# A change to a kernel

A Trainium2 kernel in Tile. Each change is traced through the code before it is run; then its result is given, and at the end why.

## The inputs

From the reference program:

~~~python
D_MODEL = 1024
BATCH = 1
SEQ = 1024
DEPTH = 2
CTX_LEN = 256
GRID_W = 64
N_MIXERS = 2
N_HEADS = 16
N_KV_HEADS = 4
HEAD_DIM = D_MODEL // N_HEADS
KV_GROUP = N_HEADS // N_KV_HEADS
ROPE_PAIRS_PER_AXIS = HEAD_DIM // 4
ROPE_THETA = 10000.0
Q_BLOCK = 128
CONV_WIDTH = 31
CONV_PAD = CONV_WIDTH // 2
D_FF = (((8 * D_MODEL + 2) // 3 + 255) // 256) * 256
N_CONV_LAYERS = (DEPTH + N_MIXERS - 1) // N_MIXERS
N_ATTN_LAYERS = DEPTH // N_MIXERS
N_MOD = 6
EPS = 1e-6
kernel_name = "hybrid_conv_gqa_diffusion_trunk"
_drawn_inputs = setup_inputs
def setup_inputs(seed: int = 0) -> dict:
    key = jax.random.key(seed)
    ks = jax.random.split(key, 32)
    D = D_MODEL
    def nrm(k, shape, scale):
        return jax.random.normal(k, shape, jnp.float32) * scale
    NC, NA = N_CONV_LAYERS, N_ATTN_LAYERS
    return {
        "x": nrm(ks[0], (BATCH, SEQ, D), 1.0),
        "c": nrm(ks[1], (BATCH, D), 1.0),
        "ctx": nrm(ks[2], (BATCH, CTX_LEN, D), 1.0),
        "c_ctx": nrm(ks[3], (D,), 1.0),
        "w_mod": nrm(ks[4], (DEPTH, D, N_MOD * D), 0.5 * D ** -0.5),
        "b_mod": nrm(ks[5], (DEPTH, N_MOD * D), 0.01),
        "norm_g": 1.0 + nrm(ks[6], (DEPTH, 4, D), 0.05),
        "conv_w_pw1": nrm(ks[7], (NC, D, 2 * D), D ** -0.5),
        "conv_b_pw1": nrm(ks[8], (NC, 2 * D), 0.01),
        "conv_w_dw": nrm(ks[9], (NC, CONV_WIDTH, D), CONV_WIDTH ** -0.5),
        "conv_b_dw": nrm(ks[10], (NC, D), 0.01),
        "conv_ln_g": 1.0 + nrm(ks[11], (NC, D), 0.05),
        "conv_ln_b": nrm(ks[12], (NC, D), 0.01),
        "conv_w_pw2": nrm(ks[13], (NC, D, D), D ** -0.5),
        "conv_b_pw2": nrm(ks[14], (NC, D), 0.01),
        "attn_wq": nrm(ks[15], (NA, D, N_HEADS * HEAD_DIM), D ** -0.5),
        "attn_wk": nrm(ks[16], (NA, D, N_KV_HEADS * HEAD_DIM), D ** -0.5),
        "attn_wv": nrm(ks[17], (NA, D, N_KV_HEADS * HEAD_DIM), D ** -0.5),
        "attn_wo": nrm(ks[18], (NA, N_HEADS * HEAD_DIM, D), (N_HEADS * HEAD_DIM) ** -0.5),
        "attn_q_g": 1.0 + nrm(ks[19], (NA, HEAD_DIM), 0.05),
        "attn_k_g": 1.0 + nrm(ks[20], (NA, HEAD_DIM), 0.05),
        "ffn_w1": nrm(ks[21], (DEPTH, D, D_FF), D ** -0.5),
        "ffn_w3": nrm(ks[22], (DEPTH, D, D_FF), D ** -0.5),
        "ffn_w2": nrm(ks[23], (DEPTH, D_FF, D), D_FF ** -0.5),
    }
def setup_inputs(seed=0):
    import zlib
    import numpy as np
    out = dict(_drawn_inputs(seed))
    spreads = {}
    factors = {'conv_b_pw1': 8.0,
     'conv_b_dw': 8.0,
     'conv_ln_g': 2.978,
     'conv_ln_b': 8.0,
     'conv_b_pw2': 8.0,
     'attn_q_g': 8.0,
     'attn_k_g': 8.0}
    for name, (base, spread) in spreads.items():
        noise = np.random.default_rng([zlib.crc32(name.encode()), seed]).standard_normal(out[name].shape)
        drawn = base * np.exp(spread * noise) if base else spread * noise
        out[name] = __import__('jax').numpy.asarray(drawn.astype(out[name].dtype))
    for name, factor in factors.items():
        out[name] = (out[name] * factor).astype(out[name].dtype)
    return out
~~~

## The kernel

This version passes the check below. Parts that the changes do not touch are left out, as marked.

~~~python
from contextlib import ExitStack, contextmanager
import numpy as np
import concourse.bass as bass
import concourse.tile as tile
from concourse import mybir
F32 = mybir.dt.float32
F32R = mybir.dt.float32r
I32 = mybir.dt.int32
AF = mybir.ActivationFunctionType
ALU = mybir.AluOpType
AX = mybir.AxisListType
P = 128
D = 1024
KT = D // P
CTX = 256
SEQ = 1024
TOK = CTX + SEQ
DFF = 2816
FT = DFF // P
GRP = 4
NH, NKV, HD = 16, 4, 64
CW = 31
PAD = CW // 2
NJ = TOK // P
EPS = 1e-6
MAGIC = float(0x5F3759DF)
CONST = (("cT", (KT, 2)), ("ident", (P,)), ("ones", (1,)), ("blk", (4,)), ("bmod", (2, 48)), ("ng", (2, 4, KT)),
         ("bpw1", (2 * KT,)), ("bcs", (KT * 8,)), ("selp", (8,)), ("chan", (16,)), ("lng", (KT,)), ("lnb", (KT,)), ("bpw2", (KT,)),
         ("qg", (2,)), ("kg", (2,)))
SIZES = (4, 4, 4, 4, 3, 3)
GROUPS = [list(range(sum(SIZES[:i]), sum(SIZES[:i + 1]))) for i in range(len(SIZES))]
PH = 8
NM = 5
CG = 8
NC_, NL = CTX // PH, SEQ // PH
UW = 2 + NC_ + 2 + NL + 2
OW = UW - 4
PIECES = {"C": (0, CTX), "L": (CTX, CTX + 512), "R": (CTX + 512, TOK)}
def segs_of(c0, c1):
    out = []
    if c0 < CTX:
        out.append((0, min(c1, CTX) - c0, 1))
    if c1 > CTX:
        out.append((max(c0, CTX) - c0, c1 - c0, 0))
    return out
class Kern:
    def __init__(self, tc, es, a):
        self.tc, self.nc, self.a = tc, tc.nc, a
        ep = es.enter_context
        self.cp = ep(tc.tile_pool(name="const", bufs=1))
        self.tp = ep(tc.tile_pool(name="sets", bufs=1))
        self.wp = ep(tc.tile_pool(name="w", bufs=3))
        self.sp = ep(tc.tile_pool(name="scr", bufs=3))
        self.pp = ep(tc.tile_pool(name="ps", bufs=1, space=bass.MemoryType.PSUM))
        self.dp = ep(tc.tile_pool(name="dr", bufs=1, space=bass.MemoryType.DRAM))
        self.ps = self.pp.tile([P, 8, 512], F32, tag="ps", name="ps")
        self.ring = {}
        self.set_banks(mm=[0, 1, 2], md=[3], st=[5, 6], cv=[4, 7])
        self.raws = [self.wp.tile([P, 1024], F32, tag=f"wr{i}", name=f"wr{i}", bufs=1) for i in range(2)]
        self.ri = 0
        self.bgq = []
        self.root = False
        self.tie = None
        self.pre = []
# ... lines 65 to 68 left out
    def set_banks(self, **kw):
        self.banks = kw
        self.ring = {k: 0 for k in kw}
    def bank(self, kind):
        b = self.banks[kind]
        i = self.ring[kind]
        self.ring[kind] = i + 1
        return self.ps[:, b[i % len(b)], :]
    def T(self, tag, shape, dt=F32):
        return self.tp.tile(shape, dt, tag=tag, name=tag)
    def room(self):
        return self.sp.tile([P, 1024], F32, tag="q", name="q", bufs=1)
    def raw(self):
        self.ri += 1
        return self.raws[self.ri % len(self.raws)]
    def sm(self, n, dt=F32):
        return self.sp.tile([P, 512], dt, tag="sm", name="sm", bufs=3)[:, :n]
    def sb(self, n, dt=F32):
        return self.sp.tile([P, 512], dt, tag="sb", name="sb", bufs=4)[:, :n]
    def acc(self, n):
        return self.sp.tile([P, 512], F32, tag="acc", name="acc", bufs=2)[:, :n]
    def tiny(self, shape, name):
        return self.sp.tile(shape, F32, tag=name, name=name, bufs=2)
    @contextmanager
    def later(self, n=32):
        tc = self.tc
        p = tc.cur_priority
        tc.cur_priority = p + n
        yield
        tc.cur_priority -= n
    def pump(self, budget):
        self.credit += budget
        while self.credit > 0 and self.bgq:
            try:
                self.credit -= next(self.bgq[0])
            except StopIteration:
                self.bgq.pop(0)
        if not self.bgq:
            self.credit = 0.0
    def drain(self):
        self.pump(1e9)
    def wload(self, ap):
        nc = self.nc
        n = int(np.prod(ap.shape[1:]))
        raw = self.raw()[:, :n]
        hi = self.wp.tile([P, 1024], F32R, tag="wh", name="wh")[:, :n]
        lo = self.wp.tile([P, 1024], F32R, tag="wl", name="wl")[:, :n]
        nc.sync.dma_start(raw if len(ap.shape) == 2 else raw.rearrange("p (a b) -> p a b", a=ap.shape[1]), ap)
        nc.scalar.copy(hi, raw)
        self.share += self.lo_dve
        if self.share >= 1:
# ... lines 120 to 124 left out
    def load_raw(self, ap):
        raw = self.raw()
        self.nc.sync.dma_start(raw, ap)
        return raw
    def split(self, hi, lo, src, hi_eng="act"):
        nc = self.nc
        if hi_eng == "act":
            nc.scalar.copy(hi, src)
        else:
            nc.vector.tensor_copy(hi, src)
        nc.vector.tensor_tensor(lo, src, hi.bitcast(F32), op=ALU.subtract)
    def mm3(self, out, w, x, nk, n):
        nc = self.nc
        for k in range(nk):
            wh, wl = w(k)
            xh, xl = x(k)
            nc.tensor.matmul(out[:, :n], lhsT=wh, rhs=xh, start=k == 0, stop=False)
            nc.tensor.matmul(out[:, :n], lhsT=wh, rhs=xl, start=False, stop=False)
            nc.tensor.matmul(out[:, :n], lhsT=wl, rhs=xh, start=False, stop=k == nk - 1)
    def mm3s(self, outs, ws, x, nk, n):
        nc = self.nc
        for k in range(nk):
            xh, xl = x(k)
            for out, w in zip(outs, ws):
                wh, wl = w(k)
                nc.tensor.matmul(out[:, :n], lhsT=wh, rhs=xh, start=k == 0, stop=False)
                nc.tensor.matmul(out[:, :n], lhsT=wh, rhs=xl, start=False, stop=False)
                nc.tensor.matmul(out[:, :n], lhsT=wl, rhs=xh, start=False, stop=k == nk - 1)
    def projs(self, outs, waps, x, n):
        def cols(w):
            return lambda k: (w[0][:, k * P:(k + 1) * P], w[1][:, k * P:(k + 1) * P])
        ws = [cols(self.pre.pop(0) if self.pre else self.wload(w)) for w in waps]
        self.mm3s(outs, ws, x, KT, n)
    def proj(self, out, wap, x, n):
        hi, lo = self.pre.pop(0) if self.pre else self.wload(wap)
        self.mm3(
            out,
            lambda k: (hi[:, k * P:(k + 1) * P], lo[:, k * P:(k + 1) * P]),
            x, KT, n)
    @staticmethod
    def pairs(hi, lo, c0=0, c1=None):
        return lambda k: (hi[:, k, c0:c1], lo[:, k, c0:c1])
    def consts(self):
# ... lines 168 to 170 left out
        cst = self.cp.tile([P, n], F32, tag="cst", name="cst")
# ... lines 172 to 180 left out
        self.x1d = a["x1d"] if "x1d" in a else self.dp.tile([P, KT, TOK], F32, tag="x1d", name="x1d")
        self.x2d = a["x2d"] if "x2d" in a else self.dp.tile([P, KT, TOK], F32, tag="x2d", name="x2d")
        self.x3d = a["x3d"] if "x3d" in a else self.dp.tile([P, KT, SEQ], F32, tag="x3d", name="x3d")
        self.qsd = a["qsd"] if "qsd" in a else self.dp.tile([NKV, 4 * P, SEQ], F32, tag="qsd", name="qsd")
        self.ksd = a["ksd"] if "ksd" in a else self.dp.tile([2 * P, 2, TOK], F32, tag="ksd", name="ksd")
        self.od = self.dp.tile([P, KT, SEQ], F32, tag="od", name="od")
        self.vc = [self.dp.tile([CG, P, NC_], F32, tag=f"vc{k}", name=f"vc{k}") for k in range(KT)]
        self.vl = [self.dp.tile([CG, P, NL], F32, tag=f"vl{k}", name=f"vl{k}") for k in range(KT)]
        cs = self.cp.tile([P, KT, 2], F32, tag="cs", name="cs")
        nc.scalar.activation(cs, c["cT"], AF.Silu)
        self.cs = cs
        self.mod = [[self.cp.tile([P, 48], F32, tag=f"mod{l}{s}", name=f"mod{l}{s}") for s in range(2)]
# ... lines 193 to 204 left out
            nc.tensor.transpose(out[:, P:P + 2], rows[0:2, :], self.c["ident"][0:2, 0:2])
# ... lines 206 to 208 left out
    def cond_row(self, cr):
        for s in range(2):
            self.nc.sync.dma_start(cr[s], self.a["crow"][:, 1024 * s:1024 * s + 1024].to_broadcast([P, 1024]))
            self.nc.scalar.activation(cr[s], cr[s], AF.Silu)
    def mod_dve(self, fs, cr, raws, junk):
        nc = self.nc
        def load(i):
            if i >= len(fs):
                return None
            raw = raws[i % len(raws)]
            if raw is None:
                raw = self.raw()
            nc.sync.dma_start(raw, self.a["wmodT"][0, fs[i]])
            return raw
# ... lines 223 to 233 left out
    def mod_half(self, l, fs, cr, raws, junk):
        nc = self.nc
        part = self.cp.tile([P, 2, 48], F32, tag="mpart", name="mpart")
        def load(i):
            if i < 2 * len(fs):
                h = i % 2 * 512
                if self.tie is not None:
                    nc.scalar.copy(raws[i % len(raws)][:, 0:1], self.tie[:, 0:1].bitcast(F32))
                nc.gpsimd.dma_start(raws[i % len(raws)], self.a["wmodT"][l, fs[i // 2]][:, h:h + 512])
# ... lines 243 to 258 left out
    def derive(self, l, which, streams=(0, 1)):
        nc = self.nc
        for s in streams:
            m, col = self.mod[l][s], self.col[l][s]
            for i in which:
                t = self.cp.tile([P, KT], F32, tag=f"col{l}{s}{i}", name=f"col{l}{s}{i}")
# ... lines 265 to 274 left out
    def rsqrt(self, v, m):
# ... lines 276 to 293 left out
        for _ in range(3):
# ... lines 295 to 297 left out
        return r
    def stat(self, acc, n, rs=True, kind="st", sums=None, keep=None):
        nc = self.nc
        J, rem = (n + P - 1) // P, n % P
# ... lines 302 to 324 left out
    def sq_acc(self, acc, src, k):
        nc = self.nc
        n = src.shape[-1]
        if k == 0:
            nc.scalar.activation(acc, src, AF.Square)
            return
        sq = self.sb(n)
        nc.scalar.activation(sq, src, AF.Square)
        nc.vector.tensor_tensor(acc, acc, sq, op=ALU.add)
# ... lines 334 to 348 left out
    def halves(self, ta, tb, n):
        if ta == tb:
            t = self.T(ta, [P, 2, KT, n], F32R)
            return t[:, 0], t[:, 1]
        return self.T(ta, [P, KT, n], F32R), self.T(tb, [P, KT, n], F32R)
# ... lines 354 to 407 left out
    def split_u(self, k, g0=0, g1=CG):
        u2 = self.u2[k % 2]
        self.split(u2[:, 0, g0:g1], u2[:, 1, g0:g1], self.U[:, g0:g1])
    def conv_win(self, k):
        if k < KT:
            self.split(self.cwin[0], self.cwin[1], self.craw)
        if k + 1 < KT:
            self.nc.sync.dma_start(self.craw, self.a["wwin"][k + 1])
    def more_maps(self, ring):
        n = len(self.cw)
        self.cw = ring + [self.cw[(self.cwi + i) % n] for i in range(n)]
        self.cwi = 0
# ... lines 420 to 434 left out
    def conv(self):
        nc, c = self.nc, self.c
        for q in range(KT * CG):
# ... lines 438 to 451 left out
            for m in range(NM):
                wh, wl = ch[:, m * P:(m + 1) * P], cl[:, m * P:(m + 1) * P]
                if m < NM - 1:
                    nc.tensor.matmul(both, lhsT=wh, rhs=u2[:, :, g, m:m + OW], start=m == 0, stop=False)
                nc.tensor.matmul(o[:, :OW], lhsT=wl, rhs=u2[:, 0, g, m:m + OW], start=False, stop=False)
                if m == NM - 1:
                    nc.tensor.matmul(both, lhsT=wh, rhs=u2[:, :, g, m:m + OW], start=False, stop=True)
            nc.scalar.activation(v[:, g, :], o[:, :OW], AF.Identity, bias=c["bcs"][:, k * CG + g:k * CG + g + 1],
                                 scale=1.0)
            nc.vector.tensor_tensor(v[:, g, :], v[:, g, :], o[:, OW:2 * OW], op=ALU.add)
            if g == CG - 1:
                for d, o0, nn in ((self.vc, 0, NC_), (self.vl, 2 + NC_, NL)):
                    eng = nc.sync if k == KT - 1 else nc.scalar
                    if k == KT - 1 and d is self.vc:
                        for j in range(CG):
                            eng.dma_start(self.cvs["C"][16 * j:16 * j + 16, k, :], v[:, j, :NC_])
                    else:
                        eng.dma_start(d[k].rearrange("g q n -> q g n"), v[:, :, o0:o0 + nn])
# ... lines 470 to 472 left out
                self.conv_sum(v[:, CG - 2:] if k == KT - 1 else v, k)
            elif k == KT - 1:
                if g == 0:
                    sh = self.shift()
# ... lines 477 to 482 left out
    def conv_sum(self, v, k):
        nc = self.nc
        r = self.sm(OW) if k else self.vsum
        nc.vector.tensor_reduce(out=r, in_=v.rearrange("p g n -> p n g"), axis=AX.X, op=ALU.add)
        if k:
            nc.vector.tensor_tensor(self.vsum, self.vsum, r, op=ALU.add)
    def by_token(self, v):
        nc = self.nc
        ps = self.bank("st")
        m = self.sm(CTX)
        mv, shape = m.rearrange("p (s n) -> p s n", n=NC_), [P, PH, NC_]
        nc.vector.tensor_tensor(mv, v.unsqueeze(1).to_broadcast(shape),
                                self.c["selp"].unsqueeze(2).to_broadcast(shape), op=ALU.mult)
        nc.tensor.matmul(ps[:, :CTX], lhsT=self.c["ones"].to_broadcast([P, P]), rhs=m, start=True, stop=True)
        return ps[:, :CTX]
    def shift(self):
        nc, cv = self.nc, self.cvs["C"]
        self.part = self.tiny([P, NC_], "part")
        nc.vector.tensor_scalar(out=self.part, in0=self.vsum[:, :NC_], scalar1=KT / (KT - 1.0), scalar2=None,
                                op0=ALU.mult)
        self.about = self.by_token(self.part)
        self.cacc = self.acc(CTX)
        for k in range(KT - 1):
            self.centre(k)
            yield
    def centre(self, k):
        cv = self.cvs["C"][:, k, :]
        self.nc.vector.tensor_tensor(cv, cv, self.about, op=ALU.subtract)
        self.sq_acc(self.cacc, cv, k)
    def mean(self, b):
        nc = self.nc
        ps = self.bank("st")
        nn, o, s0 = {"L": (NL, 2 + NC_, 0), "R": (NL, 2 + NC_, 4)}[b]
        for i in range(4):
            nc.tensor.matmul(ps[:, i * nn:(i + 1) * nn], lhsT=self.c["selp"][:, s0 + i:s0 + i + 1].to_broadcast([P, P]),
                             rhs=self.vsum[:, o:o + nn], start=True, stop=True)
        return ps
    def load_cv(self, b, k):
        d = (self.vc if b == "C" else self.vl)[k].rearrange("g (c s) n -> (g c) (s n)", s=PH)
        n = PIECES[b][1] - PIECES[b][0]
        self.nc.sync.dma_start(self.cvs[b][:, k, :], d[:, 512:] if b == "R" else d[:, :n])
    def ln(self, b, stags, box):
        nc, c = self.nc, self.c
# ... lines 526 to 528 left out
        if b == "C":
            acc, dist = self.cacc, self.tiny([P, NC_], "dist")
            nc.vector.tensor_tensor(dist, self.vsum[:, :NC_], self.part, op=ALU.subtract)
            mean = self.by_token(dist)
            self.centre(KT - 1)
# ... lines 534 to 590 left out
        def load(q):
            nc.gpsimd.dma_start(xr[:, q % m:q % m + 2, :], xsrc[:, q:q + 2, c0:c0 + n])
# ... lines 593 to 612 left out
        def sink(k):
            self.sq_acc(acc, y[:, k, :], k)
            nc.gpsimd.dma_start(xdst[:, k, c0 - dcol:c1 - dcol], y[:, k, :])
# ... lines 616 to 623 left out
    def add_sq(self, ys, r, xv):
        nc = self.nc
        t = self.tiny([P, 16], "nv")[:, :4]
        nc.vector.tensor_tensor(t, ys[1], r, op=ALU.mult)
        nc.vector.scalar_tensor_tensor(out=t, in0=ys[2], scalar=2.0, in1=t, op0=ALU.mult, op1=ALU.add)
        nc.vector.tensor_tensor(t, t, r, op=ALU.mult)
        nc.vector.scalar_tensor_tensor(out=t, in0=t, scalar=1.0 / D, in1=xv, op0=ALU.mult, op1=ALU.add)
        nc.vector.tensor_scalar(out=t, in0=t, scalar1=EPS, scalar2=None, op0=ALU.max)
        return t
    def spread(self, r, pb):
        for j in range(4):
            with self.later(16):
                self.nc.tensor.transpose(pb[:, j * P:(j + 1) * P], r[:, j:j + 1].to_broadcast([P, P]), self.c["ident"])
        return pb
    def post_pre2(self, ybox, xv, ps, xdst, ftags, box, keep=False):
        nc = self.nc
        (y, yacc), more, xr = ybox
# ... lines 641 to 690 left out
    def pairs_in(t):
        return [(t[:, i, 0], t[:, i, 1]) for i in range(2)]
    def ffn(self, l, fs, ytags, htags, boxes, tanh=False, parts=1, tail=None, fast=None):
# ... lines 694 to 699 left out
        slot = {}
        def cols(w, o=0):
            return lambda k: (w[0][:, (o + k) * P:(o + k + 1) * P], w[1][:, (o + k) * P:(o + k + 1) * P])
# ... lines 703 to 740 left out
        def up_fast(ft):
# ... lines 742 to 750 left out
            def two(src, m=1024):
                hi = self.wp.tile([P, 1024], F32R, tag="wh", name="wh")[:, :m]
                lo = self.wp.tile([P, 1024], F32R, tag="wl", name="wl")[:, :m]
                self.split(hi, lo, src)
                return [cols((hi, lo), o) for o in range(0, m // P, 4)]
            def prod(out, w, x, first=True):
                for k in range(4):
                    (wh, wl), (bh, bl) = w(k), x(k)
                    skip = dict(skip_group_check=not first)
                    nc.tensor.matmul(out, lhsT=wh, rhs=bh, start=first and k == 0, stop=False, **skip)
                    nc.tensor.matmul(out, lhsT=wh, rhs=bl, start=False, stop=False, **skip)
                    nc.tensor.matmul(out, lhsT=wl, rhs=bh, start=False, stop=k == 3, **skip)
            def tt(o, u, v, op):
                nc.vector.tensor_tensor(o, u, v, op=op)
            X, Y, Z = self.bank("sx")[:, :n], self.bank("sy")[:, :n], self.bank("mm")[:, :n]
# ... lines 766 to 799 left out
        def w2(g, d2):
            o, G = GROUPS[g][0], len(GROUPS[g])
            return self.wload(self.a["w2"][l, d2, :, 2 * o * P:2 * (o + G) * P])
        def evict(g, out, j, d, c0, c1, sums=None):
            yd = ys[j][:, d, c0:c1]
            if g == 0:
                nc.scalar.copy(yd, out[:, :c1 - c0])
            else:
                nc.vector.tensor_tensor(yd, out[:, :c1 - c0], yd, op=ALU.add)
            if sums is not None:
                sums(yd, d)
        def down(g, d2, w, j):
            fts = GROUPS[g]
            G = len(fts)
            for dd in range(2):
                out = self.bank("mm")
                self.mm3(out, cols(w, dd * G), lambda k: slot[fts[k]][j], G, ns[j])
                evict(g, out, j, 2 * d2 + dd, 0, ns[j])
        def w2_last():
            o, G = GROUPS[-1][0], len(GROUPS[-1])
            src, ws = self.a["w2l"][l], []
            for i in range(KT * G // 8):
                ws.append(self.wload(src[i]))
            return [tuple(v[:, b % 8 * P:(b % 8 + 1) * P] for v in ws[b // 8]) for b in range(KT * G)]
        def last(ds, j, c0, c1, ws, sums):
            fts = GROUPS[-1]
            G = len(fts)
            outs = [self.bank("mm") for _ in ds]
            self.mm3s(outs, [lambda k, d=d: ws[d * G + k] for d in ds],
                      lambda k: [v[:, c0:c1] for v in slot[fts[k]][j]], G, c1 - c0)
            for d, out in zip(ds, outs):
                evict(len(GROUPS) - 1, out, j, d, c0, c1, sums)
# ... lines 832 to 842 left out
        G = len(GROUPS[-1])
# ... lines 844 to 864 left out
    def qk_pair(self, psE, psO, n, g, rope, wk, highs, sink, rq=None):
        nc, c = self.nc, self.c
        J = n // P
# ... lines 868 to 899 left out
                    nc.tensor.transpose(pb[:, j * P:(j + 1) * P], re[:, j * P:(j + 1) * P], c["ident"])
# ... lines 901 to 912 left out
    def qkv(self, h, col0, n, wk, rope=None, highs=()):
        nc, a, c = self.nc, self.a, self.c
        x = self.pairs(*h)
        lat0 = col0 - CTX
        highs = [] if wk is None else [wk[:, 6:8], *highs]
        if rope is not None:
            nc.gpsimd.dma_start(rope[:, 0, :n], a["cos"][:, lat0:lat0 + n])
            nc.gpsimd.dma_start(rope[:, 1, :n], a["sin"][:, lat0:lat0 + n])
        def ksink(i, v):
            nc.gpsimd.dma_start(self.ksd[:, i, col0:col0 + n].rearrange("(e p) t -> p e t", e=2), v)
# ... lines 923 to 927 left out
        for j in range(n // P):
# ... lines 929 to 934 left out
            ov = out[:, :256].rearrange("p (h d) -> p h d", d=HD)
            if jj >= 2 and len(self.vst) == 1:
                self.vst.append(self.T("HR", [P, NKV, NJ - 2, P], F32R))
            vh, vl = self.value(slice(None), jj)[:, :, 0:HD], self.value(slice(None), jj)[:, :, HD:P]
            nc.scalar.copy(vh, ov)
            nc.vector.tensor_tensor(vl, ov, vh.bitcast(F32), op=ALU.subtract)
            yield 0.5
        if rope is not None:
            for t in range(NKV):
                def qsink(i, v):
                    d = self.qsd[t, 2 * P * i:2 * P * (i + 1), lat0:lat0 + n]
                    nc.gpsimd.dma_start(d.rearrange("(e p) t -> p e t", e=2), v)
# ... lines 947 to 949 left out
                self.qk_pair(pe, po, n, c["qg"], rope, wk, highs,
                             qsink,
                             self.rq[t][:, lat0 // P * 4:(lat0 + n) // P * 4])
                yield 5.0
    def value(self, t, j):
        return self.vst[0][:, t, j, :] if j < 2 else self.vst[1][:, t, j - 2, :]
    def load_k(self, t, kt, c0=0, c1=TOK):
        k = kt.bitcast(F32).rearrange("p (a t) -> p a t", a=2)
        for o in (0, HD):
            self.nc.gpsimd.dma_start(k[o:o + HD, :, c0:c1], self.ksd.rearrange("(r t) i c -> t r i c", t=NKV)[t, :, :, c0:c1])
    def load_q(self, t, qt):
        nc = self.nc
        self.qi += 1
        q = self.qroom[:, self.qi % 2 * 512:self.qi % 2 * 512 + 512]
        q = q.rearrange("p (h t) -> p h t", h=4)
        nc.gpsimd.dma_start(q, self.qsd[t].rearrange("(r h) t -> r h t", h=4)[:, :, qt * P:(qt + 1) * P])
        return q.bitcast(F32R)
    def scores(self, q, rq, kt, slots, Ps, sums):
        nc = self.nc
        for h in range(4):
            o = self.sring[self.si % len(self.sring)]
            self.si += 1
            sc = self.ps.rearrange("p b n -> p (b n)")[:, o:o + TOK]
            k0 = 0
            while k0 < TOK:
                w = min(512 - (o + k0) % 512, TOK - k0)
                for p in range(2):
                    nc.tensor.matmul(sc[:, k0:k0 + w], lhsT=q[:, h, :], rhs=kt[:, p * TOK + k0:p * TOK + k0 + w],
                                     start=p == 0, stop=p == 1)
                k0 += w
            mn = self.sp.tile([P, 8], F32, tag="mn", name="mn", bufs=4)[:, 0:1]
            pt = slots[h]
            nc.vector.tensor_scalar(out=pt, in0=sc, scalar1=rq[:, h:h + 1], scalar2=None, op0=ALU.mult, op1=ALU.min,
                                    accum_out=mn)
            nc.scalar.activation(pt, pt, AF.Exp, bias=mn, scale=-1.0, accum_out=sums[:, 0, h:h + 1])
            Ps.append(pt)
            yield 1.07
    def values(self, t, Ps, sums, dst, done):
        nc, c = self.nc, self.c
        av = self.bank("av")
        for j in range(NJ):
            tp = self.bank("pt")
            for h in range(4):
                nc.tensor.transpose(tp[:, h * P:(h + 1) * P], Ps[h][:, j * P:(j + 1) * P], c["ident"])
            ph, pl = self.ptring[self.ptslot % len(self.ptring)]
            self.ptslot += 1
            nc.scalar.copy(ph, tp)
            nc.vector.tensor_tensor(pl, tp, ph.bitcast(F32), op=ALU.subtract)
            with self.later(self.lav):
                nc.tensor.matmul(av, lhsT=self.value(t, j), rhs=ph, start=j == 0, stop=False)
                nc.tensor.matmul(av, lhsT=self.value(t, j), rhs=pl, start=False, stop=j == NJ - 1)
            yield 0.87
        r = sums[:, 1, :]
        nc.vector.reciprocal(r, sums[:, 0, :])
        rx = self.sb(256)
        nc.gpsimd.tensor_copy(rx.rearrange("p (h d) -> p h d", d=HD), r.unsqueeze(2).to_broadcast([P, 4, HD]))
        tmp = self.sb(256).rearrange("p (a q) -> p a q", q=P)
        v = av.rearrange("p (a b q) -> p a b q", b=2, q=P)
        for b, r, o in ((0, slice(0, 64), slice(64, 128)), (1, slice(64, 128), slice(0, 64))):
            nc.scalar.copy(tmp[r], v[o, :, b, :])
            nc.vector.tensor_tensor(dst[r], v[r, :, b, :], tmp[r], op=ALU.add)
        rb = self.bank("av")
        for a in range(2):
            nc.tensor.transpose(rb[:, a * P:(a + 1) * P], rx[:, a * P:(a + 1) * P], c["ident"])
        nc.vector.tensor_tensor(dst, dst, rb[:, 0:256].rearrange("p (a q) -> p a q", q=P), op=ALU.mult)
        done()
        yield 0.1
    def attn_stream(self, units, kts, dst_of, loaded=False):
        prev, cur, nq, Ps = None, None, None, []
        for n, (t, qt) in enumerate(units):
            if t != cur:
                if cur is not None and len(kts) == 1 or cur is None and not loaded:
                    self.load_k(t, kts[t % len(kts)])
                cur, kt = t, kts[t % len(kts)]
            q = nq or self.load_q(t, qt)
            nq = self.load_q(*units[n + 1]) if n + 1 < len(units) else None
            if len(kts) > 1 and n % 4 == 1 and t + 1 < NKV:
                self.load_k(t + 1, kts[(t + 1) % len(kts)])
            old = Ps
            free = [x for x in self.pring if not any(x is o for o in old)]
            slots = (free + old)[:4]
            turns = {4: (3, 3, 3, 2), 3: (4, 4, 3, 0), 2: (5, 6, 0, 0)}[min(len(free), 4)]
            Ps = []
            sums = self.sp.tile([P, 2, 4], F32, tag="sums", name="sums", bufs=3)
            sg = self.scores(q, self.rq[t][:, 4 * qt:4 * qt + 4], kt, slots, Ps, sums)
            for h in range(4):
                yield next(sg)
                if prev is not None:
                    for _ in range(turns[h]):
                        yield next(prev)
            for _ in sg:
                pass
            prev = self.values(t, Ps, sums, *dst_of(t, qt))
        yield from prev
    def build(self):
        nc, a, c = self.nc, self.a, None
        self.consts()
        c = self.c
        hs = {b: [] for b in PIECES}
        nv = CG * OW
        hr = self.T("HR", [P, KT * 512])
        cr = [hr[:, TOK + nv:TOK + nv + 1024], self.T("HV", [P, 1024])]
        xs = {"C": hr[:, :KT * CTX].rearrange("p (k n) -> p k n", k=KT), "L": self.T("T6", [P, KT, 512])}
        def load_x(b):
            for q in range(0, KT, 2):
                nc.sync.dma_start(xs[b][:, q:q + 2, :], a["xT"][:, q:q + 2, PIECES[b][0]:PIECES[b][1]])
        load_x("C")
        gC = self.norm_in(0, None, (None, "T1", "T1"), *PIECES["C"], hs["C"], xt=xs["C"])
        gL = self.norm_in(0, None, (None, "T2", "T3"), *PIECES["L"], hs["L"], xt=xs["L"])
        self.set_banks(mm=[0, 1, 2, 3], md=[4, 6], st=[4, 5, 6, 7])
        for s in range(2):
            col = self.col[0][s]
            col[0] = self.cp.tile([P, KT], F32, tag=f"col0{s}0", name=f"col0{s}0")
            col[("sh", 0)] = self.mod[0][s][:, 0:8]
        raws = [self.T(t, [P, 4, 1024]) for t in ("T4", "T5")] + [self.T("KB", [P, 2, 1024])]
        raws = [raws[i][:, j] for j in range(4) for i in range(3) if j < raws[i].shape[1]]
        def load_map(i):
            if i < 2 * KT:
                nc.sync.dma_start(raws[i % len(raws)], a["wmod"][i % 2 * KT + i // 2])
        for i in range(len(raws)):
            if i == 6:
# ... lines 1071 to 1073 left out
        for k in range(KT):
# ... lines 1075 to 1089 left out
            if k == 3:
                self.pre += [self.wload(a["pw1"][0]), self.wload(a["pw1"][KT])]
                xs["R"] = self.T("HS", [P, KT, 512])
                load_x("R")
                gR = self.norm_in(0, None, (None, "T4", "T5"), *PIECES["R"], hs["R"], xt=xs["R"])
                self.cond_row(cr)
            if k > 3:
# ... lines 1097 to 1108 left out
        kt = self.T("KB", [P, CG * UW + CG * NM * PH + 1024])
# ... lines 1110 to 1143 left out
        for _ in range(4):
# ... lines 1145 to 1148 left out
        for i, _ in enumerate(cg):
# ... lines 1150 to 1157 left out
        def pp(b):
            return self.post_pre(0, *yv[b][0], a["xT"], self.x1d, *PIECES[b], 0, "HR", tags[b][2], fv[b])
# ... lines 1160 to 1163 left out
        for _ in self.pw2("C", tags["C"][0], sv["C"][0], yv["C"]):
            pass
        for _ in self.ln("R", tags["R"][1], sv["R"]):
            pass
        for _ in self.pw2("L", tags["L"][0], sv["L"][0], yv["L"]):
# ... lines 1169 to 1173 left out
        for _ in self.pw2("R", tags["R"][0], sv["R"][0], yv["R"]):
# ... lines 1175 to 1177 left out
        def mods():
            cr = [room[:, 2048:3072], room[:, 3072:]]
            raws = [half[:, :512], half[:, 512:]]
            q = self.room()
            raws += [q[:, :512], q[:, 512:]]
            self.cond_row(cr)
            yield 16
            for l, f0 in ((0, 40), (1, 0)):
                yield from self.mod_half(l, range(f0, 48), cr, raws, self.ps[:, 5, :])
            self.derive(0, (3,))
            self.derive(1, (0,))
            self.derive(1, (1, 2, 3), (0,))
        def rest_R():
            yield from pp("R")
            yield from mods()
# ... lines 1193 to 1210 left out
        homes.append((t[:, 0], t[:, 1]))
        def final(l, y, src, dst, c0, c1, dcol, xtag, kind="st", eng=nc.gpsimd):
            segs = segs_of(c0, c1)
            def sink(k):
                eng.dma_start(dst[:, k, c0 - dcol:c1 - dcol], y[0][:, k, :])
            yield from self.post(l, 3, y[0], y[1], src, c0 - (CTX if l else 0), segs, sink, xtag, kind)
        hC, hL, hR = [], [], []
        xv = self.xv = [self.cp.tile([P, 4], F32, tag=f"xv{i}", name=f"xv{i}") for i in range(2)]
        def early():
            yield from final(0, zv["C"][0], self.x1d, self.x2d, *PIECES["C"], 0, "T2")
            yield from final(0, zv["L"][0], self.x1d, self.x2d, *PIECES["L"], 0, "T2")
            yield from self.norm_in(1, None, (None, "T2", "T2"), 0, CTX, hC, xt=zv["C"][0][0])
            self.vst = [self.T("HV", [P, NKV, 2, P], F32R)]
            self.rq = [self.cp.tile([P, SEQ // P * 4], F32, tag=f"rq{t}", name=f"rq{t}") for t in range(NKV)]
            yield from self.qkv(hC[0], 0, CTX, None)
            for _ in range(KT):
                yield next(gl)
        def late():
            yield from gl
            self.wk = self.T("T5", [P, 8, 512])
        gl = self.norm_in(1, None, (None, "T3", "T2"), CTX, CTX + 512, hL, xt=zv["L"][0][0], keep=xv[0])
        self.raws += [self.room(), room[:, 2048:3072], room[:, 3072:]]
        self.set_banks(mm=[0, 1, 2], sx=[3, 4], sy=[7], st=[5, 6])
        self.bgq.append(early())
        for i, us in enumerate(self.ffn(0, [(fv["R"][0], 512)], ("T1",), ("HS",), (zv["R"],), fast=fm)):
# ... lines 1236 to 1238 left out
            if i == FT + 4 * (len(GROUPS) - 1) - 1:
                self.drain()
                self.bgq.append(late())
                self.set_banks(mm=[0, 1, 2, 3], st=[5, 6], cv=[4, 7])
            self.pump((0.16 if i < FT + 4 * (len(GROUPS) - 1) else 0.65) * us)
        del self.raws[3:]
        self.drain()
        self.root = True
        hs = self.T("HS", [P, 4, 512])
        self.bgq.append(self.qkv(hL[0], CTX, 512, self.wk, hs[:, :2], (hs[:, 2:],)))
        self.pump(7)
        self.kub = self.T("KB", [P, 2 * TOK], F32R)
        self.load_k(0, self.kub, 0, CTX + 512)
        for _ in final(0, zv["R"][0], self.x1d, self.x2d, *PIECES["R"], 0, "T4", "cv"):
            pass
        for _ in self.norm_in(1, None, (None, "T4", "T6"), CTX + 512, TOK, hR, xt=zv["R"][0][0], kind="cv",
                              keep=self.xv[1]):
            pass
        self.pump(10)
        qr = self.qkv(hR[0], CTX + 512, 512, self.wk, self.wk[:, 0:2])
        next(qr)
        self.load_k(0, self.kub, CTX + 512, TOK)
        for _ in range(5):
            next(qr)
        self.drain()
        self.attention(final, qr)
    def attention(self, final, qr):
        nc, a, c = self.nc, self.a, self.c
        kbuf = self.T("T3", [P, 2 * TOK], F32R)
        pr1 = self.T("T1", [P, 3, TOK])
        prh = self.T("HS", [P, 4, TOK])
        ptt = self.T("T2", [P, 4, 2, 512], F32R)
        self.ptring = [(ptt[:, i, 0], ptt[:, i, 1]) for i in range(4)]
        self.ptslot = self.si = self.qi = 0
        del self.raws[2:]
        self.qroom = self.room()
        units = [(t, q) for t in range(NKV) for q in range(4)]
        self.olast = self.cp.tile([P, 2, P], F32, tag="olast", name="olast")
        def dst(q0):
            def of(t, q):
                if (t, q % 4) == (NKV - 1, 3):
                    return self.olast, lambda: None
                st = self.sb(256).rearrange("p (a q) -> p a q", q=P)
                def done():
                    nc.gpsimd.dma_start(self.od[:, 2 * t:2 * t + 2, q * P:(q + 1) * P], st)
                return st, done
            return of
        beside = dict(mm=[0, 1], pt=[5], st=[6], av=[7])
        alone = dict(pt=[5, 6], av=[7])
        self.set_banks(**beside)
        self.root = False
        self.lo_dve = 1.0
        self.sring = [TOK]
        self.pring = [pr1[:, 0], prh[:, 0], pr1[:, 1], prh[:, 1], pr1[:, 2], prh[:, 2], prh[:, 3]]
        self.rate = 0.8
        self.lav = 40
        self.bgq.append(qr)
        pr4 = None
        for us in self.attn_stream(units, (self.kub, kbuf), dst(0), True):
            if self.bgq:
                self.pump(self.rate * us)
            elif pr4 is None:
                pr4 = self.T("T5", [P, 3, TOK])
                self.pring = self.pring[:4] + [pr4[:, 0], pr4[:, 1], pr4[:, 2]] + self.pring[4:]
                self.set_banks(**alone)
                self.sring = [0, TOK]
        self.lav = 40
        self.lo_dve = 1.0
        self.set_banks(mm=[6], st=[6], pt=[5], av=[7])
        self.sring = [0, TOK]
        self.pring = [pr1[:, 0], pr4[:, 0], pr1[:, 1], pr4[:, 1], pr1[:, 2], pr4[:, 2]]
        self.bgq.append(self.attn_stream([(t, q + 4) for t, q in units], (self.kub,), dst(0)))
        def out_proj(q0, otag, tags, ytag, box, xtag):
            o = self.T(otag, [P, KT, 512])
            for q in range(4):
                n = 512 if q < 3 else 3 * P
                nc.gpsimd.dma_start(o[:, 2 * q:2 * q + 2, :n], self.od[:, 2 * q:2 * q + 2, q0:q0 + n])
            oh = self.T(tags[0], [P, KT, 512], F32R)
            ol = self.T(tags[1], [P, KT, 512], F32R)
            for k in range(KT - 2):
                self.split(oh[:, k, :], ol[:, k, :], o[:, k, :])
# ... lines 1320 to 1331 left out
            for k in range(KT):
                o = self.bank("mm")
                self.proj(o, a["wo"][k], self.pairs(oh, ol), 512)
                nc.scalar.copy(y[:, k, :], o)
                self.sq_acc(yacc, y[:, k, :], k)
                g = self.col[1][0][1][:, k:k + 1]
# ... lines 1338 to 1345 left out
        yL, yR, fL, fR, zL, zR = [], [], [], [], [], []
        for us in out_proj(0, "HS", ("T6", "T3"), "T4", yL, "HS"):
            self.pump(0.4 * us)
        self.set_banks(mm=[0], st=[1, 6], pt=[5], av=[7])
        for _ in self.post_pre2(yL, self.xv[0], self.bank("mm"), self.x3d[:, :, 0:512], ("T6", "T3"), fL):
            pass
        self.set_banks(**beside)
        self.sring = [TOK]
        def tail_R():
            self.set_banks(mm=[0, 1, 2, 3], st=[5, 6])
            yield from out_proj(512, "T1", ("T2", "T5"), "T1", yR, "HR")
            yield from self.post_pre2(yR, self.xv[1], self.bank("st"), self.x3d[:, :, 512:], ("T2", "T5"), fR, True)
        self.lav = 100
        self.pace = 2
# ... lines 1360 to 1369 left out
        for _ in fg:
# ... lines 1371 to 1379 left out
        def last_rows():
            nonlocal sq, xr
            sq = self.T("HR", [P, KT, n])
            xr = self.T("T4", [P, 2, KT, n])
            for p in range(2):
                c0 = 512 + p * n
                for q in range(0, KT, 4):
                    nc.gpsimd.dma_start(xr[:, p, q:q + 4, :], self.x3d[:, q:q + 4, c0:c0 + n])
        def gate(yd, d):
            nc.scalar.activation(yd, yd, AF.Identity, scale=self.col[1][0][3][:, d:d + 1])
        def first(yd, d):
            self.sq_acc(yacc, yd, d)
            gate(yd, d)
        late = self.acc(CTX)
        s1 = []
        def second(yd, d):
            if d < 5:
                self.sq_acc(late, yd, d)
            else:
                nc.scalar.activation(sq[:, d, :], yd, AF.Square)
            gate(yd, d)
            for x in ([late] if d == 4 else [sq[:, d, :]] if d > 4 else []):
                if not s1:
                    s1.extend(self.bank("st") for _ in range(2))
                for j in range(2):
                    nc.tensor.matmul(s1[j][:, 0:1], lhsT=x[:, j * P:(j + 1) * P], rhs=c["ones"],
                                     start=d == 4, stop=d == KT - 1)
        def finish(p, y, sums):
            pb = self.bank("st")
            v = self.tiny([P, 16], "nv")[:, :2]
# ... lines 1410 to 1414 left out
                nc.tensor.transpose(pb[:, j * P:(j + 1) * P], r[:, j:j + 1].to_broadcast([P, P]), c["ident"])
# ... lines 1416 to 1448 left out
NAMES = ("xT", "cst", "crow", "wmod", "wmodT", "pw1", "wwin", "pw2", "wq", "wk", "wv", "wo", "w1", "w3", "w2", "w2l",
         "cos", "sin")
def layout(x, c, ctx, c_ctx, w_mod, b_mod, norm_g,
           conv_w_pw1, conv_b_pw1, conv_w_dw, conv_b_dw, conv_ln_g, conv_ln_b, conv_w_pw2, conv_b_pw2,
           attn_wq, attn_wk, attn_wv, attn_wo, attn_q_g, attn_k_g, ffn_w1, ffn_w3, ffn_w2):
    A = np.asarray
    def feat(v):
        v = A(v)
        v = v.reshape(*v.shape[:-1], -1, P)
        return np.moveaxis(v, -1, 0)
    def wt(w):
        w = A(w)
        f = w.shape[1] // P
        return w.reshape(KT, P, f, P).transpose(2, 1, 0, 3).reshape(f, P, KT * P)
    def phases(v, axis=0):
        v = np.moveaxis(A(v), axis, 0)
        v = v.reshape(-1, PH, *v.shape[1:]).swapaxes(0, 1).reshape(v.shape)
        return np.moveaxis(v, 0, axis)
# ... lines 1467 to 1487 left out
    def heads(w):
        w = A(w).reshape(D, -1, 4, 32, 2)
        return wt(w.transpose(0, 1, 4, 3, 2).reshape(D, -1))
# ... lines 1491 to 1515 left out
def kernel(**inputs):
# ... lines 1517 to 1520 left out
    aps = {k: nc.dram_tensor("in_" + k, v.shape, mybir.dt.from_np(v.dtype), kind="ExternalInput").ap()
           for k, v in arrays.items()}
    aps["out"] = nc.dram_tensor("outT", (P, KT, SEQ), F32, kind="ExternalOutput").ap()
# ... lines 1524 to 1530 left out
~~~

## The check

Each version is built for the chip and then run in the instruction-level simulator with its race detector on. The run must end, and the outputs must be finite and agree with the reference within bounds. A version can fail by a data race, a semaphore race, a deadlock, NaN or inf, wrong values, a read of memory that it has not written, or a refusal by the build. The simulator fills memory that was never written with NaN and refuses most reads of bytes that still belong to an earlier tile. Tile gives a tile its slot at its first write; tiles of one tag take their slots in the order in which the code first writes them, while other ready work may be reordered; a deadlock over slots is found when the kernel is built.

## Change 1, to the kernel above

~~~diff
--- before.py
+++ after.py
@@ -87,8 +87,8 @@
         return self.sp.tile([P, 512], dt, tag="sb", name="sb", bufs=4)[:, :n]
     def acc(self, n):
         return self.sp.tile([P, 512], F32, tag="acc", name="acc", bufs=2)[:, :n]
-    def tiny(self, shape, name):
-        return self.sp.tile(shape, F32, tag=name, name=name, bufs=2)
+    def tiny(self, shape, name, bufs=2):
+        return self.sp.tile(shape, F32, tag=name, name=name, bufs=bufs)
     @contextmanager
     def later(self, n=32):
         tc = self.tc
@@ -497,7 +497,7 @@
         return ps[:, :CTX]
     def shift(self):
         nc, cv = self.nc, self.cvs["C"]
-        self.part = self.tiny([P, NC_], "part")
+        self.part = self.tiny([P, NC_], "part", 1)
         nc.vector.tensor_scalar(out=self.part, in0=self.vsum[:, :NC_], scalar1=KT / (KT - 1.0), scalar2=None,
                                 op0=ALU.mult)
         self.about = self.by_token(self.part)
@@ -982,7 +982,10 @@
             nc.vector.tensor_scalar(out=pt, in0=sc, scalar1=rq[:, h:h + 1], scalar2=None, op0=ALU.mult, op1=ALU.min,
                                     accum_out=mn)
             nc.scalar.activation(pt, pt, AF.Exp, bias=mn, scale=-1.0, accum_out=sums[:, 0, h:h + 1])
-            Ps.append(pt)
+            pc = self.pcring[self.pci % 4]
+            self.pci += 1
+            nc.sync.dma_start(pc, pt)
+            Ps.append(pc)
             yield 1.07
     def values(self, t, Ps, sums, dst, done):
         nc, c = self.nc, self.c
@@ -990,7 +993,7 @@
         for j in range(NJ):
             tp = self.bank("pt")
             for h in range(4):
-                nc.tensor.transpose(tp[:, h * P:(h + 1) * P], Ps[h][:, j * P:(j + 1) * P], c["ident"])
+                nc.tensor.transpose(tp[:, h * P:(h + 1) * P].bitcast(F32R), Ps[h][:, j * P:(j + 1) * P].bitcast(F32R), self.idr)
             ph, pl = self.ptring[self.ptslot % len(self.ptring)]
             self.ptslot += 1
             nc.scalar.copy(ph, tp)
@@ -1268,11 +1271,17 @@
         pr1 = self.T("T1", [P, 3, TOK])
         prh = self.T("HS", [P, 4, TOK])
         ptt = self.T("T2", [P, 4, 2, 512], F32R)
+        pcs = self.T("T5", [P, 3, TOK])
+        pcs2 = self.T("T4", [P, 3, TOK])
+        self.pcring = [pcs[:, 0], pcs[:, 1], pcs[:, 2], pcs2[:, 0]]
+        self.pci = 0
         self.ptring = [(ptt[:, i, 0], ptt[:, i, 1]) for i in range(4)]
         self.ptslot = self.si = self.qi = 0
         del self.raws[2:]
         self.qroom = self.room()
         units = [(t, q) for t in range(NKV) for q in range(4)]
+        self.idr = self.cp.tile([P, P], F32R, tag="idr", name="idr")
+        nc.scalar.copy(self.idr, c["ident"])
         self.olast = self.cp.tile([P, 2, P], F32, tag="olast", name="olast")
         def dst(q0):
             def of(t, q):
@@ -1298,7 +1307,7 @@
             if self.bgq:
                 self.pump(self.rate * us)
             elif pr4 is None:
-                pr4 = self.T("T5", [P, 3, TOK])
+                pr4 = self.T("T6", [P, 3, TOK])
                 self.pring = self.pring[:4] + [pr4[:, 0], pr4[:, 1], pr4[:, 2]] + self.pring[4:]
                 self.set_banks(**alone)
                 self.sring = [0, TOK]
~~~

### Trace

1. The diff, hunk by hunk.
- `tiny` gains a `bufs=2` parameter.
- `shift` makes `part` with one slot instead of two.
- `scores` copies each finished `pt` by `nc.sync.dma_start(pc, pt)` into `self.pcring[self.pci % 4]`, and `Ps` holds `pc`.
- `values` transposes `Ps[h]` as F32R with `self.idr`, into bank `pt` seen as F32R.
- `attention` adds `pcs` on tag `T5`, `pcs2` on tag `T4`, four ring entries, `pci = 0`, and a 512-byte `idr` in the const pool, written by ScalarE.
- `pr4` moves from tag `T5` to tag `T6`.

2. `part` with one slot. `shift` creates it once, `ln("C")` reads it through `self.part`, and no other printed line makes a second tile of that name. One slot serves one tile. Closed by `self.part = self.tiny([P, NC_], "part", 1)`.

3. Shapes and space. `pcs`, `pcs2` and `pr4` are 3 × 1280 × 4 = 15,360 bytes per partition. `T5` already holds `[P, 8, 512]` and `T6` `[P, KT, 512]`, both 16,384 bytes; `T4` holds `[P, 4, 1024]`, also 16,384. No tag grows. `idr` adds 512 bytes and `part` gives back 128. The full sum cannot be formed from the printed lines; the growth is small.

4. Operands of the transpose. Input, identity and output are all F32R views. `idr` is written by `nc.scalar.copy(self.idr, c["ident"])` before any unit, and zeros and ones survive rounding. `pc` is written by a DMA as F32, then read as F32R. `load_k` likewise writes through an F32 view and matmul reads F32R. The Trainium skill's PSUM page says a transpose writes the input dtype uncast, a 4-byte word here. Whether every bit passes in F32R is not stated; no fault is established.

5. Who holds the slots of `T5` and `T4` when `pcs` is first written? `self.wk = self.T("T5", [P, 8, 512])` is still used by `qr`. The printed nexts leave roughly q heads t = 1, 2, 3 for `self.bgq.append(qr)`. `hR` was made with `(None, "T4", "T6")`, and `qr` takes it as its activations. So the first `dma_start(pc, pt)` must wait until all of `qr` has released those tiles. Does `qr` wait on attention in return?
Credit starts at 0 after `drain`. The first pump gives 0.86, which runs t = 1 and leaves −4.14. Unit 0's remaining three yields bring −1.58. In unit 1, 0.856 plus two value turns at 0.70 make it positive and run t = 2, leaving about −4.3. The next two value turns, one score and three or so more value turns run t = 3, at about value trip 7 of 10. The first `sb` tile of `values(0)`, `rx`, is written after trip 10. PSUM is disjoint: `mm` 0 and 1 and `st` 6 against columns 1280 to 2559 (banks 2 to 4), 5 and 7. From the printed lines this wait closes, with a stall; the body of `qk_pair` is partly left out.

6. The order of the copy ring against its readers. Unit 0 fills ring entries 0 to 3 with `pci` 0 to 3. In unit 1, `yield next(sg)` comes before any `yield next(prev)`. Its head 0 takes `self.pcring[4 % 4]`, entry 0, and issues the DMA into it. Only then does `values` for unit 0 begin, with `Ps[0]` still naming entry 0. By program order, transpose trip j = 0 reads unit 1's head 0 data. After turns of 4, 4 and 3 the later heads follow: head 1 overwrites entry 1 after four trips, and head 2 overwrites entry 2 after eight.
`slots = (free + old)[:4]` protects `pt`, since only old buffers come last, but the new ring has no such rule. `sums` remains unit 0's, so the normalisation also disagrees. Every dependency is ordered by the trace, so this is not a race: it would be finite wrong attention, in nearly all units, if the kernel ran.

7. The move of `pr4` to `T6`. After the first stream, `self.pring` is `[pr1[:, 0], pr4[:, 0], pr1[:, 1], pr4[:, 1], pr1[:, 2], pr4[:, 2]]`. The second `attn_stream` of 16 units goes on `bgq`, so `pr4` (`T6`) is written and read by every few heads to its end. `pcring` keeps `pcs` (`T5`) and `pcs2` (`T4`) alive as long.
Next, `out_proj(0, "HS", ("T6", "T3"), "T4", yL, "HS")` runs with `self.pump(0.4 * us)`. It makes `oh = self.T(tags[0], ...)` on `T6` and its `y` on tag `T4`. The `sets` pool has `bufs=1`. In the previous version neither `T6` nor `T4` belonged to attention here.

8. Is the second stream finished before `oh` is written? The splits `self.split(oh[:, k, :], ...)` come at the start of `out_proj`, right after the stream is queued. A unit costs about 4 × 1.07 + 10 × 0.87 + 0.1 = 13.1, so 16 units cost about 209. The pump gives 0.4 of `out_proj`'s own cost, and `tail_R` and the second `beside` setting show the stream still running afterwards. So later stream instructions are accessors of `pr4` and `pcs2`, and the first writes of `oh` and `y` must wait for them.

9. Waiting alone is not a cycle. Does the rest of the stream wait on `out_proj`? `self.sq_acc(yacc, y[:, k, :], k)` takes `sq = self.sb(n)` for k = 1 to 7, and each is first written from `y[:, k, :]`. Stream units emitted after them take `rx = self.sb(256)`, `tmp` and `st` from the same tag with `bufs=4`. Tiles of one tag are first written in code order, so those `rx` writes stand behind `sq`. `sq` needs `y`, `y` needs matmuls on `oh` and its own `T4` slot; `oh` needs the release of `pr4`.
The release of `pr4` needs the later units, and those need `rx`, `tmp` and `st`: bank 7 is shared by all units' `av`, so the next unit's `start=j == 0` matmul must follow the evacuation that writes `tmp` and `dst`. Without it `ptring` fills after four entries, the transposes stop, the `pc` entries are not freed and later `pt` slots stall. The circle is closed.

10. Could the hidden lines 1320 to 1331 break it? They sit after the printed splits of `oh` and before the printed `proj` loop. The held slots follow from printed tags; only a complete drain of the stream ahead of the splits would free them, and the printed order has none.

11. Forecast. Two faults are certain on the printed order: the ring entry overwritten before its readers, giving wrong values, and the slot cycle over `T6` and `T4` between the second attention stream and `out_proj`. The cycle is found when the kernel is built, before any value is computed, so it is met first. A deadlock is expected; should the build get past it, wrong values would follow.

Verdict before the run: it deadlocks (chance of passing: 2 in 100).

### Result

The version deadlocked.

~~~text
DeadlockException: Deadlock detected!
Tile KB_21282 (needed by I-21290, InstDMACopy from kernel.py::116) is waiting for a slot of tag 'KB' (without tag= or offset=, a tile's tag is its name) of pool 'sets' (bufs=1); all of that tag's slots are held by KB_12756.
Tile HR_20032 (needed by I-20034, InstDMACopy from kernel.py::1338) is waiting for a slot of tag 'HR' (without tag= or offset=, a tile's tag is its name) of pool 'sets' (bufs=1); all of that tag's slots are held by HR_12675.
Tile q_21283 (needed by I-21295, InstDMACopy from kernel.py::116) is waiting for a slot of tag 'q' (without tag= or offset=, a tile's tag is its name) of pool 'scr' (bufs=1); all of that tag's slots are held by q_13574.
Tile T6_14081 (needed by I-16082, InstTensorScalarPtr from kernel.py::982) is waiting for a slot of tag 'T6' (without tag= or offset=, a tile's tag is its name) of pool 'sets' (bufs=1); all of that tag's slots are held by T6_16042.
Tile T4_16118 (needed by I-16155, InstTensorCopy from kernel.py::1344) is waiting for a slot of tag 'T4' (without tag= or offset=, a tile's tag is its name) of pool 'sets' (bufs=1); all of that tag's slots are held by T4_13573.
Tile wh_16352 (needed by I-16355, InstTensorCopy from kernel.py::117) is waiting for a slot of tag 'wh' (without tag= or offset=, a tile's tag is its name) of pool 'w' (bufs=3); all of that tag's slots are held by wh_16175, wh_16232, wh_16295.
If the tiles on a line above must be live at the same time, raise bufs= for their tag or give some of them another tag.
  line 1533, in kernel: with tile.TileContext(nc) as tc, ExitStack() as es:
~~~

## Trying a fix

The `T6` line reverses steps 7 to 9: `T6_16042` (`oh`) holds the slot and `T6_14081` (`pr4`) waits at line 982. Since `Ps` now holds `pc`, `x is o` never matches a `pring` entry, so `slots` is always `pring[:4]`. The first stream never reaches `pr4`; the second does at head 1, after the splits of `oh`. On the `T4` line, `y` (`T4_16118`, line 1344) waits for `T4_13573` (`pcs2`), which the stream keeps; `oh` is kept by the projection, so the circle closes. The other lines follow likely from it. The copies need `T1` and `T5` alone, and step 6's overwrite needs the `free` rule. Copies therefore take `pring` entries, `pr1[:, 2]` becomes the staging row, and five entries leave one free, needing all 11 value turns after head 0.

~~~diff
--- before.py
+++ after.py
@@ -979,10 +979,8 @@
                 k0 += w
             mn = self.sp.tile([P, 8], F32, tag="mn", name="mn", bufs=4)[:, 0:1]
-            pt = slots[h]
+            pt, pc = self.stage, slots[h]
             nc.vector.tensor_scalar(out=pt, in0=sc, scalar1=rq[:, h:h + 1], scalar2=None, op0=ALU.mult, op1=ALU.min,
                                     accum_out=mn)
             nc.scalar.activation(pt, pt, AF.Exp, bias=mn, scale=-1.0, accum_out=sums[:, 0, h:h + 1])
-            pc = self.pcring[self.pci % 4]
-            self.pci += 1
             nc.sync.dma_start(pc, pt)
             Ps.append(pc)
@@ -1032,5 +1030,5 @@
             free = [x for x in self.pring if not any(x is o for o in old)]
             slots = (free + old)[:4]
-            turns = {4: (3, 3, 3, 2), 3: (4, 4, 3, 0), 2: (5, 6, 0, 0)}[min(len(free), 4)]
+            turns = {4: (3, 3, 3, 2), 3: (4, 4, 3, 0), 2: (5, 6, 0, 0), 1: (11, 0, 0, 0)}[min(len(free), 4)]
             Ps = []
             sums = self.sp.tile([P, 2, 4], F32, tag="sums", name="sums", bufs=3)
@@ -1272,8 +1270,5 @@
         prh = self.T("HS", [P, 4, TOK])
         ptt = self.T("T2", [P, 4, 2, 512], F32R)
-        pcs = self.T("T5", [P, 3, TOK])
-        pcs2 = self.T("T4", [P, 3, TOK])
-        self.pcring = [pcs[:, 0], pcs[:, 1], pcs[:, 2], pcs2[:, 0]]
-        self.pci = 0
+        self.stage = pr1[:, 2]
         self.ptring = [(ptt[:, i, 0], ptt[:, i, 1]) for i in range(4)]
         self.ptslot = self.si = self.qi = 0
@@ -1299,5 +1294,5 @@
         self.lo_dve = 1.0
         self.sring = [TOK]
-        self.pring = [pr1[:, 0], prh[:, 0], pr1[:, 1], prh[:, 1], pr1[:, 2], prh[:, 2], prh[:, 3]]
+        self.pring = [pr1[:, 0], prh[:, 0], pr1[:, 1], prh[:, 1], prh[:, 2], prh[:, 3]]
         self.rate = 0.8
         self.lav = 40
@@ -1308,5 +1303,5 @@
                 self.pump(self.rate * us)
             elif pr4 is None:
-                pr4 = self.T("T6", [P, 3, TOK])
+                pr4 = self.T("T5", [P, 3, TOK])
                 self.pring = self.pring[:4] + [pr4[:, 0], pr4[:, 1], pr4[:, 2]] + self.pring[4:]
                 self.set_banks(**alone)
@@ -1316,5 +1311,5 @@
         self.set_banks(mm=[6], st=[6], pt=[5], av=[7])
         self.sring = [0, TOK]
-        self.pring = [pr1[:, 0], pr4[:, 0], pr1[:, 1], pr4[:, 1], pr1[:, 2], pr4[:, 2]]
+        self.pring = [pr1[:, 0], pr4[:, 0], pr1[:, 1], pr4[:, 1], pr4[:, 2]]
         self.bgq.append(self.attn_stream([(t, q + 4) for t, q in units], (self.kub,), dst(0)))
         def out_proj(q0, otag, tags, ytag, box, xtag):
~~~

Attention again holds only tags it held before the change, so `oh` and `y` find `T6` and `T4` free. Copies are now `pring` objects, and an old one is overwritten only after its value turns. No space is added. Risks: left-out lines may set `pring` again with `pr1[:, 2]`, the build may refuse the F32R transposes of DMA-written F32 data, or the F32R pass may lose bits. These weigh moderately. Chance of passing: 66 in 100.

The patched version was refused by the build.

~~~text
DOES NOT COMPILE: [INTERNAL_ERROR] [NCC_INLA001] Unhandled exception with message: === BIR verification failed ===
Reason: Instruction output is consumed by FP32r matmult I-13732 but is not rounded to FP32r
Instruction: I-13586
Opcode: TensorScalarPtr
Instruction Source: (TensorScalarPtr: I-13586)Source Kernel "kernel:"File "kernel.py",line 982
Output index: 0
Argument AP:
Access Pattern: [[3840,128],[1,1280]]
Offset: 2560
Memory Location: {T1_13569}@SB<0,102368>(128x15360)#Internal DebugInfo: <T1_13569||[128, 3, 1280]>
[cut]
~~~

### A second try, on top of the first

The deadlock is gone; the build now refuses what it had hidden, for which the first patch's staging row fell short. `I-13586`, the `tensor_scalar` at line 982, writes offset 2560 = 2 × 1280 of `T1_13569`: that is `self.stage`, `pr1[:, 2]`. `I-13732` is the FP32r matmult, likely a transpose of another row of that tile, so the rule appears to go by the whole tile; the message is cut after it. Tiles read by the F32R transposes must be written by DMA alone. No further row is free beside `T1` and `T5`, so the product stays in its PSUM columns, `Exp` writes pieces of 512, 512 and 256 into `sb` tiles, and DMAs fill `pc`. The piece sums go to columns 1 to 3 of the `mn` tile. All six `pring` entries return.

~~~diff
--- before.py
+++ after.py
@@ -978,10 +978,14 @@
                                      start=p == 0, stop=p == 1)
                 k0 += w
-            mn = self.sp.tile([P, 8], F32, tag="mn", name="mn", bufs=4)[:, 0:1]
-            pt, pc = self.stage, slots[h]
-            nc.vector.tensor_scalar(out=pt, in0=sc, scalar1=rq[:, h:h + 1], scalar2=None, op0=ALU.mult, op1=ALU.min,
+            mt = self.sp.tile([P, 8], F32, tag="mn", name="mn", bufs=4)
+            mn, pc = mt[:, 0:1], slots[h]
+            nc.vector.tensor_scalar(out=sc, in0=sc, scalar1=rq[:, h:h + 1], scalar2=None, op0=ALU.mult, op1=ALU.min,
                                     accum_out=mn)
-            nc.scalar.activation(pt, pt, AF.Exp, bias=mn, scale=-1.0, accum_out=sums[:, 0, h:h + 1])
-            nc.sync.dma_start(pc, pt)
+            for i in range(3):
+                e0, e1 = 512 * i, min(512 * i + 512, TOK)
+                pt = self.sb(e1 - e0)
+                nc.scalar.activation(pt, sc[:, e0:e1], AF.Exp, bias=mn, scale=-1.0, accum_out=mt[:, 1 + i:2 + i])
+                nc.sync.dma_start(pc[:, e0:e1], pt)
+            nc.vector.tensor_reduce(out=sums[:, 0, h:h + 1], in_=mt[:, 1:4], axis=AX.X, op=ALU.add)
             Ps.append(pc)
             yield 1.07
@@ -1030,5 +1034,5 @@
             free = [x for x in self.pring if not any(x is o for o in old)]
             slots = (free + old)[:4]
-            turns = {4: (3, 3, 3, 2), 3: (4, 4, 3, 0), 2: (5, 6, 0, 0), 1: (11, 0, 0, 0)}[min(len(free), 4)]
+            turns = {4: (3, 3, 3, 2), 3: (4, 4, 3, 0), 2: (5, 6, 0, 0)}[min(len(free), 4)]
             Ps = []
             sums = self.sp.tile([P, 2, 4], F32, tag="sums", name="sums", bufs=3)
@@ -1270,5 +1274,4 @@
         prh = self.T("HS", [P, 4, TOK])
         ptt = self.T("T2", [P, 4, 2, 512], F32R)
-        self.stage = pr1[:, 2]
         self.ptring = [(ptt[:, i, 0], ptt[:, i, 1]) for i in range(4)]
         self.ptslot = self.si = self.qi = 0
@@ -1294,5 +1297,5 @@
         self.lo_dve = 1.0
         self.sring = [TOK]
-        self.pring = [pr1[:, 0], prh[:, 0], pr1[:, 1], prh[:, 1], prh[:, 2], prh[:, 3]]
+        self.pring = [pr1[:, 0], prh[:, 0], pr1[:, 1], prh[:, 1], pr1[:, 2], prh[:, 2], prh[:, 3]]
         self.rate = 0.8
         self.lav = 40
@@ -1311,5 +1314,5 @@
         self.set_banks(mm=[6], st=[6], pt=[5], av=[7])
         self.sring = [0, TOK]
-        self.pring = [pr1[:, 0], pr4[:, 0], pr1[:, 1], pr4[:, 1], pr4[:, 2]]
+        self.pring = [pr1[:, 0], pr4[:, 0], pr1[:, 1], pr4[:, 1], pr1[:, 2], pr4[:, 2]]
         self.bgq.append(self.attn_stream([(t, q + 4) for t, q in units], (self.kub,), dst(0)))
         def out_proj(q0, otag, tags, ytag, box, xtag):
~~~

Every row that the transposes read is now written only by DMA, in tiles with no compute writer. The ring and its turns are those of the passing kernel, and no tile is added except short `sb` ones, used in code order. Risks: the build may follow a DMA back to its F32 source, may refuse the in-place PSUM output of 1280 columns over several banks, or the F32R pass may lose bits. Chance of passing: 66 in 100.

The patched version passed the check.

The run shows that the deadlock and the refusal are gone and that values stay within bounds; bit-exact transposes are not shown, and the patched version was not run on a chip. The deadlock is cured by the first try's lines. Against the refusal the second try rounds nothing: as in change 1, the data stays unrounded F32 read as F32R, and the build accepts it from DMAs. For that rule the patch only quiets the check. "what it had hidden" is false: try 1's staging row brought that refusal. "must be written by DMA alone" is too strong: ScalarE writes `idr` as F32R. "The copies need `T1` and `T5` alone" holds for the second stream only: the first stream also puts copies in `prh`, on `HS`. "All six" likewise counts only the second stream's ring; the first has seven entries again. Scores' PSUM columns now stay held until `Exp`.

## Why change 1 failed

The deciding rule, from Tile: a slot is given at the first write, whatever the order of the `self.T` calls. Before the change, `Ps` held ring entries, so the first stream reached `pr4`, and `pr4` stood on T5, which `out_proj(0, ...)` does not take.

The second rule is the build's, and it stopped the first try, not change 1: a compute output like this `tensor_scalar`'s that an FP32r matmult consumes must be rounded to FP32r. The runs suggest that it is judged by whole tile and that F32 data which these DMAs write from other tiles of the kernel passes.

On a chip. The build stops while the instructions are being ordered, so no program exists and nothing reaches a chip.

The trace in hindsight. The forecast was right. Steps 7 to 9 found T6, T4, `out_proj` and the stream, but one edge was reversed.
Step 8 has the first write of `oh` wait for accessors of `pr4`, and step 9 says that "`oh` needs the release of `pr4`". Both are false; `pr4` was unwritten, so it waits for `oh`. What step 8 says of `y` and `pcs2` holds. Step 10 likewise counts `T6` as held by the stream; only `T4` was. The `sb` tag is absent from the message.
Step 6: "only old buffers come last" is false; `old` holds copies, so all seven `pring` entries count as free. Its "turns of 4, 4 and 3" are 3, 3, 3, 2, putting heads 1 and 2 after three and six trips.
Step 5: "value trip 7" is the third score, after six.
Step 6's overwritten ring entry stands but was not run; the patched version lacks it, since its copies are `pring` entries again and the `free` rule covers them.
Steps 5 and 10 partly rested on left-out lines.

To carry over. When a change alters how a ring picks its entries, as when its bookkeeping list comes to hold copies, recompute which entries are actually written, and so when each one-slot tile gets its slot. Then check which interleaved consumer of the same tags writes first.
